# A change to a kernel

A Trainium2 kernel in Tile for eight cores. Each change is traced through the code before it is run; then its result is given, and at the end why.

## The inputs

From the reference program:

~~~python
D_MODEL = 2048
BATCH = 1
SEQ = 512
DEPTH = 2
N_MIXERS = 2
N_FOX_LAYERS = (DEPTH + 1) // 2
N_RET_LAYERS = DEPTH // 2
FOX_HEAD_DIM = 128
FOX_HEADS = D_MODEL // FOX_HEAD_DIM
FOX_WIDTH = FOX_HEADS * FOX_HEAD_DIM
FOX_BLOCK = 128
FOX_IN_COLS = 4 * FOX_WIDTH + FOX_HEADS
RET_QK_DIM = 256
RET_HEADS = D_MODEL // RET_QK_DIM
RET_V_DIM = 2 * RET_QK_DIM
RET_QK_WIDTH = RET_HEADS * RET_QK_DIM
RET_V_WIDTH = RET_HEADS * RET_V_DIM
RET_CHUNK = 128
RET_IN_COLS = 2 * RET_QK_WIDTH + 2 * RET_V_WIDTH
ROPE_BASE = 10000.0
LN_EPS = 1e-5
GN_EPS = 1e-6
QK_EPS = 1e-6
DEEPNORM_ALPHA = (2.0 * DEPTH) ** 0.25
DEEPNORM_BETA = (8.0 * DEPTH) ** -0.25
kernel_name = "fox_retnet_interleaved_deepnorm"
_drawn_inputs = setup_float32
def setup_float32(seed: int = 0) -> dict:
    key = jax.random.key(0)
    ks = jax.random.split(key, 10)
    std_in = D_MODEL ** -0.5
    fox_col_scale = jnp.ones((FOX_IN_COLS,), jnp.float32).at[2 * FOX_WIDTH:3 * FOX_WIDTH].set(DEEPNORM_BETA)
    ret_col_scale = jnp.ones((RET_IN_COLS,), jnp.float32).at[
        2 * RET_QK_WIDTH:2 * RET_QK_WIDTH + RET_V_WIDTH].set(DEEPNORM_BETA)
    x = jax.random.normal(ks[0], (BATCH, SEQ, D_MODEL), jnp.float32)
    fox_w_in = jax.random.normal(ks[1], (N_FOX_LAYERS, D_MODEL, FOX_IN_COLS), jnp.float32) * std_in * fox_col_scale
    fox_b_f = 3.0 + 0.5 * jax.random.normal(ks[2], (N_FOX_LAYERS, FOX_HEADS), jnp.float32)
    fox_q_gain = 1.0 + 0.02 * jax.random.normal(ks[3], (N_FOX_LAYERS, FOX_HEAD_DIM), jnp.float32)
    fox_k_gain = 1.0 + 0.02 * jax.random.normal(ks[4], (N_FOX_LAYERS, FOX_HEAD_DIM), jnp.float32)
    fox_w_out = (jax.random.normal(ks[5], (N_FOX_LAYERS, FOX_WIDTH, D_MODEL), jnp.float32)
                 * (FOX_WIDTH ** -0.5) * DEEPNORM_BETA)
    ret_w_in = jax.random.normal(ks[6], (N_RET_LAYERS, D_MODEL, RET_IN_COLS), jnp.float32) * std_in * ret_col_scale
    ret_w_out = (jax.random.normal(ks[7], (N_RET_LAYERS, RET_V_WIDTH, D_MODEL), jnp.float32)
                 * (RET_V_WIDTH ** -0.5) * DEEPNORM_BETA)
    ln_gain = 1.0 + 0.02 * jax.random.normal(ks[8], (DEPTH, D_MODEL), jnp.float32)
    ln_bias = 0.02 * jax.random.normal(ks[9], (DEPTH, D_MODEL), jnp.float32)
    return {"x": x, "fox_w_in": fox_w_in, "fox_b_f": fox_b_f, "fox_q_gain": fox_q_gain,
            "fox_k_gain": fox_k_gain, "fox_w_out": fox_w_out, "ret_w_in": ret_w_in,
            "ret_w_out": ret_w_out, "ln_gain": ln_gain, "ln_bias": ln_bias}
def setup_float32(seed=0):
    import zlib
    import numpy as np
    out = dict(_drawn_inputs(seed))
    spreads = {}
    factors = {'fox_b_f': 55.256, 'fox_q_gain': 31.324, 'fox_k_gain': 87.062}
    for name, (base, spread) in spreads.items():
        noise = np.random.default_rng([zlib.crc32(name.encode()), seed]).standard_normal(out[name].shape)
        drawn = base * np.exp(spread * noise) if base else spread * noise
        out[name] = __import__('jax').numpy.asarray(drawn.astype(out[name].dtype))
    for name, factor in factors.items():
        out[name] = (out[name] * factor).astype(out[name].dtype)
    return out
def setup_inputs():
    return {k: jnp.asarray(v).astype(jnp.bfloat16) for k, v in setup_float32(0).items()}
~~~

## The kernel

This version passes the check below. Parts that the changes do not touch are left out, as marked.

~~~python
from contextlib import ExitStack
import ml_dtypes
import numpy as np
import concourse.bass as bass
from concourse import mybir
F = mybir.ActivationFunctionType
A = mybir.AluOpType
X = mybir.AxisListType.X
BF = mybir.dt.bfloat16
F32 = mybir.dt.float32
FR = mybir.dt.float32r
ALPHA = 4.0 ** 0.25
AXES = ("core_a", "core_b", "hbm")
def input_shard_spec():
    return {
        "x": (None, None, AXES),
        "fox_w_out": (None, None, AXES),
        "ret_w_out": (None, AXES, None),
    }
def _tables():
    p = np.arange(128)
    ident = np.eye(128)
# ... lines 23 to 28 left out
    hsel[[1, 33], 128:256] = 1.0
    packed = np.concatenate([mask, selj, hsel], axis=1).astype(ml_dtypes.bfloat16)
    blk = (p[:, None] % 16 == p[None, :] % 16).astype(np.float32) / 2048
    f32pack = np.concatenate([ident.astype(np.float32), blk], axis=1)
    inv = 10000.0 ** (-np.arange(0, 256, 2, dtype=np.float64) / 256)
    ang = (np.arange(512, dtype=np.float32)[None, :] * inv.astype(np.float32)[:, None]).astype(np.float64)
    cs = np.stack([np.cos(ang), np.sin(ang)], axis=1).astype(np.float32)
    lg = np.log1p(-np.exp2(-5.0 - np.arange(8)))
    d = np.arange(512)[None, :] - p[:, None]
    dec = np.where(d >= 0, np.exp(np.maximum(d, 0)[None] * lg[:, None, None]), 0.0) / 16.0
    return ident.astype(ml_dtypes.bfloat16), packed, f32pack, cs, dec.reshape(8 * 128, 512).astype(np.float32)
class Later:
    def __init__(self):
        self.q = []
    def add(self, ns, fn):
        self.q.append([ns, fn])
    def tick(self, ns):
        for e in self.q:
            e[0] -= ns
        due = [e for e in self.q if e[0] <= 0]
        self.q = [e for e in self.q if e[0] > 0]
        for e in due:
            e[1]()
    def flush(self):
        self.tick(1e9)
later = Later()
def _weave(main, side):
    for need in side:
        while need > 0:
            got = next(main, None)
            if got is None:
                break
            later.tick(got)
            need -= got
    return main
def _mix(main, side):
    for need in side:
        yield 500
        while need > 0:
            got = next(main, None)
            if got is None:
                break
            need -= got
            yield got
    yield from main
def _drain(gen):
    for got in gen:
        later.tick(got)
def kernel(tc, ins, outs):
    E = mybir.EngineType
    later.q.clear()
    with tc.manual_schedule(engines={E.PE, E.Activation, E.DVE}):
        _kernel(tc, ins, outs)
def _kernel(tc, ins, outs):
    nc = tc.nc
    PE, ACT, DVE, POOL, SP = nc.tensor, nc.scalar, nc.vector, nc.gpsimd, nc.sync
# ... lines 85 to 91 left out
    SYNC = mybir.DependencyInfo(mybir.DependencyClass.Sync, mybir.DependencyReason.DATA)
    loads = []
    def load(dst, src, depth=2):
        i = SP.dma_start(out=dst, in_=src)
        if len(loads) >= depth:
            tc.add_manual_dep(i.ins, loads[-depth].ins.name, SYNC, reason="paced loads")
        loads.append(i)
        return i
    GROUPS = [list(range(8))]
    with ExitStack() as es:
        cp = es.enter_context(tc.sbuf_pool(name="const", bufs=1))
        wp = es.enter_context(tc.sbuf_pool(name="work", bufs=2))
# ... lines 104 to 111 left out
        def acc(shape=(128, 512), dt=F32):
            return pacc.tile(list(shape), dt, name="acc")
        def sc(shape=(128, 512), dt=F32):
            return psc.tile(list(shape), dt, name="sc")
        def tr(shape=(128, 512), dt=BF):
            return ptr.tile(list(shape), dt, name="tr")
        def sm(shape=(128, 512), dt=F32):
            return psm.tile(list(shape), dt, name="sm")
        def flat(t):
            return t[:].rearrange("p a b -> p (a b)")
        wf = fwp.tile([128, 16, 4, 256], BF, name="wf")
        xT = [fp.tile([128, 8, 2, 256], BF, name=f"xT{b}") for b in range(2)]
        yT = [fp.tile([128, 8, 2, 256], BF, name=f"yT{b}") for b in range(2)]
        x4 = fp.tile([128, 4, 256], BF, name="x4")
        xv = ins["x"][0].rearrange("(k p) c -> p k c", p=128)
        identt = cp.tile([128, 128], BF, name="ident")
        ident = identt[:]
        SP.dma_start(out=x4[:, 0:2, :], in_=xv[:, 0:2, :])
        ACT.dma_start(out=ident, in_=ident_d[:])
        ACT.preload_act_table_set("natural_log_exp_and_others")
        pid = SP.partition_id()
        wcol = bass.ds(pid * 256, 256)
        wi4 = ins["fox_w_in"][0][:, 0:8192].rearrange("(k p) (g c) -> k p g c", p=128, g=4)
        KS = list(range(0, 16, 2)) + list(range(1, 16, 2))
        wff = fp.tile([128, 16, 2], BF, name="wff")
        wfl = {}
        def load_wf(ns, depth=5):
            for n in ns:
                kk = KS[n]
                wfl[kk] = load(wf[:, kk, :, :], wi4[kk][:, :, wcol], depth=depth)
        load_wf(range(4))
        SP.dma_start(out=x4[:, 2:4, :], in_=xv[:, 2:4, :])
        dum = wp.tile([128, 512], BF, name="dum", tag="dum", bufs=1)
        DVE.memset(dum[:], 0.0)
        pk = cp.tile([128, 512], BF, name="pk")
        cmask, selj, hselb = pk[:, 0:128], pk[0:8, 128:256], pk[0:34, 256:512]
        fpk = cp.tile([128, 256], F32, name="fpk")
        identf, blkf = fpk[:, 0:128], fpk[:, 128:256]
        gqb = cp.tile([128, 2], BF, name="gqb")
        gqk = cp.tile([128, 1], F32, name="gqk")
        bfl = cp.tile([2, 1], BF, name="bfl")
        bff = cp.tile([2, 1], F32, name="bff")
        lgb = cp.tile([128, 2, 2], BF, name="lgb")
        lg = cp.tile([128, 2, 2], F32, name="lg")
        hsel = cp.tile([34, 256], FR, name="hsel")
        identr = cp.tile([128, 128], FR, name="identr")
        def load_small():
            apid = ACT.partition_id()
            i = ACT.dma_start(out=pk[:], in_=packed_d[:])
            tc.add_manual_dep(i.ins, wfl[KS[7]].ins.name, SYNC, reason="paced loads")
            ACT.dma_start(out=fpk[:], in_=f32_d[:])
            for i, nm in enumerate(("fox_q_gain", "fox_k_gain")):
                ACT.dma_start(out=gqb[:, i:i + 1], in_=ins[nm][0].rearrange("(p o) -> p o", o=1))
            ACT.dma_start(out=bfl[:], in_=ins["fox_b_f"].rearrange("o h -> h o")[bass.ds(apid * 2, 2), :])
            for i, nm in enumerate(("ln_gain", "ln_bias")):
                ACT.dma_start(out=lgb[:, i, :], in_=ins[nm][0, bass.ds(apid * 256, 256)].rearrange("(t p) -> p t", p=128))
        def prep_small():
            DVE.tensor_copy(bff[:], bfl[:])
            DVE.tensor_copy(hsel[:], hselb)
            DVE.tensor_copy(identr[:], ident)
            DVE.scalar_tensor_tensor(gqk[:], gqb[:, 0:1], 128.0 ** -0.5, gqb[:, 1:2], A.mult, A.mult)
            DVE.tensor_scalar(gqk[:], gqk[:], 128.0, None, A.mult)
            DVE.tensor_copy(lg[:], lgb[:])
        def const_col(v, name):
            t = cp.tile([128, 1], F32, name=name)
            DVE.memset(t[:], v)
            return t
        c_rms = const_col(128.0 * 1e-6, "c_rms")
        c_ln = const_col(1e-5, "c_ln")
        c_gn = const_col(1e-6, "c_gn")
        ones = cp.tile([128, 128], F32, name="ones")
        DVE.memset(ones[:], 1.0)
        onesr = cp.tile([128, 128], FR, name="onesr")
        DVE.tensor_copy(onesr[:], ones[:])
        wo = cp.tile([128, 16, 256], BF, name="wo")
        wr = cp.tile([128, 16, 2, 256], BF, name="wr")
        wv = cp.tile([128, 16, 512], BF, name="wv")
        cst = cp.tile([128, 2, 512], F32, name="cst")
        dec = cp.tile([128, 512], F32, name="dec")
        g2 = cp.tile([128, 2, 256], F32, name="g2")
        g2l = cp.tile([8, 2, 256], BF, name="g2l")
# ... lines 193 to 195 left out
        def load_rest():
            for k in range(0, 16, 4):
                load(wo[:, k:k + 4, :], wov[:, k:k + 4, :])
            load(cst[:], cs_d[:])
            for g in range(2):
                for k in range(0, 16, 4):
                    load(wr[:, k:k + 4, g, :], rw[:, k:k + 4, g * 2048:(g + 1) * 2048][:, :, wcol])
            for k in range(0, 16, 2):
                load(wv[:, k:k + 2, :], rw[:, k:k + 2, 4096:8192][:, :, vcol])
            load(dec[:], dec_d[bass.ds(pid * 128, 128), :])
            for i, nm in enumerate(("ln_gain", "ln_bias")):
                load(g2l[:, i, :], ins[nm][1].rearrange("(j f) -> j f", j=8))
        hT = [cp.tile([128, 8, 2, 256], BF, name=f"hT{b}") for b in range(2)]
        st = [cp.tile([128, 8, 4], F32, name=f"st{b}") for b in range(2)]
        hr = [cp.tile([128, 256], BF, name=f"hr{q}") for q in range(4)]
        class Exchange:
            def __init__(self, cc):
                self.cc, self.it = cc, iter(cc.sems)
            def __call__(self, dst, src, after=None, **kw):
                s = next(self.it)
                inc = self.cc.remote_dma_broadcast_einops(dst, src, remote_sem=s, **kw)
                if after is not None:
                    tc.add_manual_dep(self.cc.last_trigger.ins, after.ins.name, SYNC, reason="send order")
                self.cc.wait_inc(s, inc, acquire=[dst])
        def chain(*gens):
            for g in gens:
                yield from g
        xo = [fp.tile([128, 2, 256], BF, name=f"xo{b}") for b in range(2)]
        qT = [fp.tile([128, 2, 256], FR, name=f"qT{b}") for b in range(2)]
        kT = [fp.tile([128, 2, 256], FR, name=f"kT{b}") for b in range(2)]
        sg = [fp.tile([128, 2, 256], BF, name=f"sg{b}") for b in range(2)]
        vf = [fp.tile([128, 2, 256], BF, name=f"vf{b}") for b in range(2)]
        cb = [fp.tile([2, 256], F32, name=f"cb{b}") for b in range(2)]
        ch = [fp.tile([34, 256], FR, name=f"ch{b}") for b in range(2)]
        hown = [cp.tile([128, 2, 256], BF, name=f"ho{b}") for b in range(2)]
        rq = [cp.tile([128, 2, 256], BF, name="rq0")]
        rk = [cp.tile([128, 2, 256], BF, name="rk0")]
        rv = [cp.tile([128, 2, 512], BF, name="rv0")]
        rg = [cp.tile([128, 4, 256], BF, name="rg0")]
        for b in range(2):
            DVE.tensor_copy(ch[b][:], dum[0:34, 0:256])
        def silu1(src):
            hc = wp.tile([128, 512], F32, name="hc", tag="fa")
            DVE.tensor_scalar(hc[:], src, -40.0, None, A.max)
            return hc
        def silu2(dst, hc):
            e = wp.tile([128, 512], F32, name="sgm", tag="fb")
            ACT.activation(e[:], hc[:], F.Exp, scale=-1.0)
            ACT.activation(e[:], e[:], F.Ln, bias=1.0)
            ACT.activation(e[:], e[:], F.Exp, scale=-1.0)
            later.add(1600, lambda: DVE.tensor_tensor(dst, hc[:], e[:], A.mult))
        def silu(dst, src):
            silu2(dst, silu1(src))
        def x_in(b, xchg, after=None):
            t = tr([128, 2, 256])
            for kt in range(2):
                for r in range(2):
                    PE.transpose(t[:, kt, r * 128:(r + 1) * 128], x4[:, 2 * b + r, kt * 128:(kt + 1) * 128], ident)
                if b == 0:
                    DVE.tensor_copy(xo[b][:, kt, :], t[:, kt, :])
                    xchg(xT[b][:, :, kt, :], xo[b][:, kt, :], repeat="R p f -> S p R f")
            if b == 1:
                DVE.tensor_copy(xo[b][:], t[:])
                xchg(xT[b][:], xo[b][:], after=after, repeat="R p k f -> S p R k f")
        def xk(b, kk):
            return xT[b][:, kk // 2, kk % 2, :]
        pf = [None, None]
        def fox_f(b):
            p = sm([128, 2, 2])
            for r in range(2):
                for n, kk in enumerate(KS):
                    PE.matmul(p[:, r, :], xk(b, kk)[:, r * 128:(r + 1) * 128], wff[:, kk, :],
                              start=n == 0, stop=n == 15)
            fs = wp.tile([128, 2, 2], F32, name="fs")
            DVE.tensor_copy(fs[:], p[:])
            pf[b] = fs
        def fox_gate_cum(b):
            pt = sm([2, 256])
            for r in range(2):
                PE.matmul(pt[:, r * 128:(r + 1) * 128], pf[b][:, r, :], identf, start=True, stop=True)
            zb = wp.tile([2, 256], F32, name="zb", bufs=1)
            DVE.tensor_scalar(zb[:], pt[:], bff[:], None, A.add)
            az = wp.tile([2, 256], F32, name="az", bufs=1)
            ACT.activation(az[:], zb[:], F.Abs)
            ACT.activation(az[:], az[:], F.Exp, scale=-1.0)
            ACT.activation(az[:], az[:], F.Ln, bias=1.0)
            later.add(900, lambda: fox_cum(b, zb, az))
        def fox_cum(b, zb, az):
            lf = wp.tile([2, 256], F32, name="lf", bufs=1)
            DVE.scalar_tensor_tensor(lf[:], zb[:], 0.0, az[:], A.min, A.subtract)
            DVE.tensor_tensor_scan(cb[b][:], ones[0:2, 0:1].to_broadcast([2, 256]), lf[:],
                                   0.0 if b == 0 else cb[0][:, 255:256], A.mult, A.add)
            DVE.tensor_scalar(ch[b][0:2, :], cb[b][:], -1.0, None, A.mult)
            DVE.scalar_tensor_tensor(ch[b][32:34, :], cb[b][:], -1.0, ch[b][0:2, :].bitcast(F32), A.mult, A.subtract)
        def fox_norm1(a):
            sq = wp.tile([128, 512], FR, name="sq", tag="fc")
            ACT.activation(sq[:], flat(a), F.Square)
            return sq
        def fox_norm2(a, sq, dst, gain):
            ss = sc()
            PE.matmul(ss[:], onesr[:], sq[:], start=True, stop=True)
            rs = wp.tile([128, 512], F32, name="rs", tag="fd")
            ACT.activation(rs[:], ss[:], F.Ln, bias=c_rms[:])
            ACT.activation(rs[:], rs[:], F.Exp, scale=-0.5)
            def mul():
                if gain is not None:
                    DVE.scalar_tensor_tensor(flat(dst), flat(a), gain[:], rs[:], A.mult, A.mult)
                else:
                    DVE.tensor_tensor(flat(dst), flat(a), rs[:], A.mult)
            later.add(1200, mul)
        def fox_projA():
            accs = [acc([128, 2, 256]) for _ in range(4)]
            for n, kk in enumerate(KS):
                s, e = n == 0, n == 15
                for g in (0, 1, 3):
                    for h in range(2):
                        PE.matmul(accs[g][:, h, :], wf[:, kk, g, h * 128:(h + 1) * 128], xk(0, kk),
                                  start=s and h == 0, stop=e and h == 1, skip_group_check=True)
                for r in range(2):
                    PE.matmul(accs[2][:, r, :], xk(0, kk)[:, r * 128:(r + 1) * 128], wf[:, kk, 2, :],
                              start=s and r == 0, stop=e and r == 1, skip_group_check=True)
                if n == 9:
                    x_in(1, c1x, after=wfl[KS[12]])
            return accs
        def fox_sideA(accs):
            sk = fox_norm1(accs[1])
            sq = fox_norm1(accs[0])
            hc = silu1(flat(accs[3]))
            fox_f(0)
            fox_gate_cum(0)
            yield 500
            fox_norm2(accs[1], sk, kT[0], None)
            fox_norm2(accs[0], sq, qT[0], gqk)
            ACT.activation(flat(vf[0]), flat(accs[2]), F.Copy)
            yield 3300
            later.flush()
            yield from fox_attn(0, lambda: silu2(flat(sg[0]), hc))
            yield 2500
            yield from fox_out(0)
        def fox_projB():
            b = 1
            for g in (1, 0):
                a = acc([128, 2, 256])
                for n, kk in enumerate(KS):
                    for h in range(2):
                        PE.matmul(a[:, h, :], wf[:, kk, g, h * 128:(h + 1) * 128], xk(b, kk),
                                  start=n == 0 and h == 0, stop=n == 15 and h == 1, skip_group_check=True)
                    yield 262
                sq = fox_norm1(a)
                if g == 1:
                    fox_f(b)
                    ka, ks = a, sq
                    yield 900
                else:
                    fox_norm2(ka, ks, kT[b], None)
                    fox_gate_cum(b)
                    qa, qs = a, sq
            a = acc([128, 2, 256])
            for r in range(2):
                for n, kk in enumerate(KS):
                    PE.matmul(a[:, r, :], xk(b, kk)[:, r * 128:(r + 1) * 128], wf[:, kk, 2, :],
                              start=n == 0, stop=n == 15)
                    yield 131
                if r == 0:
                    fox_norm2(qa, qs, qT[b], gqk)
            ACT.activation(flat(vf[b]), flat(a), F.Copy)
        def fox_gateB():
            b = 1
            a = acc([128, 2, 256])
            for h in range(2):
                for n, kk in enumerate(KS):
                    PE.matmul(a[:, h, :], wf[:, kk, 3, h * 128:(h + 1) * 128], xk(b, kk),
                              start=n == 0, stop=n == 15)
                    yield 131
            silu(flat(sg[b]), flat(a))
        def fox_attn(b, mid=None):
            yo = fp.tile([128, 2, 256], BF, name=f"yo{b}")
            prs, pts = {}, {}
            def S(qi, h):
                nk = (2 * b + qi + 1) * 128
                s = sc()
                lq = qT[b][:, h, qi * 128:(qi + 1) * 128]
                hs = hsel[:, h * 128:(h + 1) * 128]
                parts = [(bb, 256 * bb, min(256, nk - 256 * bb)) for bb in range(b + 1)]
                for bb, o, n in parts:
                    PE.matmul(s[:, o:o + n], lq, kT[bb][:, h, 0:n], start=bb == 0, stop=False, skip_group_check=True)
                for bb, o, n in parts:
                    PE.matmul(s[:, o:o + n], hs, ch[bb][:, 0:n], start=False, stop=False, skip_group_check=True)
                PE.matmul(s[:, nk - 128:nk], ident, cmask, start=False, stop=True, skip_group_check=True)
                nm = wp.tile([128, 1], F32, name="nm")
                DVE.tensor_reduce(nm[:], s[:, 0:nk], X, A.max, negate=True)
                pr = wp.tile([128, 512], BF, name="pr")
                su = wp.tile([128, 1], F32, name="su")
                ACT.activation(pr[:, 0:nk], s[:, 0:nk], F.Exp, bias=nm[:], accum_out=su[:])
                prs[qi, h] = pr, su
            def T(qi, h):
                nk = (2 * b + qi + 1) * 128
                pr, su = prs[qi, h]
                rc = wp.tile([128, 1], F32, name="rc")
                DVE.reciprocal(rc[:], su[:])
                DVE.tensor_scalar(pr[:, 0:nk], pr[:, 0:nk], rc[:], None, A.mult)
                t = tr()
                for kb in range(nk // 128):
                    PE.transpose(t[:, kb * 128:(kb + 1) * 128], pr[:, kb * 128:(kb + 1) * 128], ident)
                pt = wp.tile([128, 512], BF, name="pt")
                DVE.tensor_copy(pt[:, 0:nk], t[:, 0:nk])
                pts[qi, h] = pt
            def V(h):
                later.flush()
                po = sm([128, 2, 128])
                for qi in range(2):
                    nk = 2 * b + qi + 1
                    for kb in range(nk):
                        PE.matmul(po[:, qi, :], vf[kb // 2][:, kb % 2, h * 128:(h + 1) * 128],
                                  pts[qi, h][:, kb * 128:(kb + 1) * 128], start=kb == 0, stop=kb == nk - 1)
                DVE.tensor_tensor(yo[:, h, :], po[:].rearrange("p a b -> p (a b)"), sg[b][:, h, :], A.mult)
                c1x(yT[b][:, :, h, :], yo[:, h, :], repeat="R p f -> S p R f")
            later.flush()
            S(0, 0)
            yield 300
            S(1, 0)
            yield 900
            T(0, 0)
            S(0, 1)
            yield 500
            T(1, 0)
            S(1, 1)
            if mid is not None:
                mid()
# ... lines 425 to 432 left out
        def fox_out(b):
            a = acc([128, 2, 256])
            z = wp.tile([128, 2, 256], FR, name="z", bufs=1)
            zq = wp.tile([128, 2, 256], FR, name="zq", tag="fc")
            for half in range(2):
                for ct in range(2):
                    for r in range(8):
                        kk = 2 * r + half
                        PE.matmul(a[:, ct, :], wo[:, kk, ct * 128:(ct + 1) * 128], yT[b][:, r, half, :],
                                  start=half == 0 and ct == 0 and r == 0, stop=half == 1 and r == 7,
                                  skip_group_check=True)
                    if half == 1:
                        DVE.scalar_tensor_tensor(z[:, ct, :], xo[b][:, ct, :], ALPHA, a[:, ct, :], A.mult, A.add)
                        ACT.activation(zq[:, ct, :], z[:, ct, :].bitcast(F32), F.Square)
            yield 1000
            ps = sm([128, 4, 2])
            for r in range(2):
                for i, t in enumerate((z, zq)):
                    for ct in range(2):
                        PE.matmul(ps[:, r * 2 + i, :], t[:, ct, r * 128:(r + 1) * 128], onesr[:, 0:2],
                                  start=ct == 0, stop=ct == 1, skip_group_check=True)
            so = wp.tile([128, 4], F32, name="so")
            DVE.tensor_copy(so[:], ps[:, :, 0])
            c1x(st[b][:], so[:], repeat="R p f -> S p R f")
            yield 2200
            s1 = wp.tile([128, 4], F32, name="s1")
            DVE.tensor_reduce(s1[:], st[b][:].rearrange("p r s -> p s r"), X, A.add)
            mr = wp.tile([128, 2, 2], F32, name="mr")
            s1v = s1[:].rearrange("p (r s) -> p r s", s=2)
            DVE.tensor_scalar(mr[:, 0, :], s1v[:, :, 0], -1.0 / 2048, None, A.mult)
            m2 = wp.tile([128, 2], F32, name="m2")
            DVE.tensor_tensor(m2[:], mr[:, 0, :], mr[:, 0, :], A.mult)
            DVE.scalar_tensor_tensor(m2[:], s1v[:, :, 1], 1.0 / 2048, m2[:], A.mult, A.subtract)
            ACT.activation(m2[:], m2[:], F.Ln, bias=c_ln[:])
            ACT.activation(mr[:, 1, :], m2[:], F.Exp, scale=-0.5)
            ms = []
            for i in range(2):
                for r in range(2):
                    m = wp.tile([128, 128], FR, name="mb", bufs=4)
                    DVE.tensor_scalar(m[:], ones[:], mr[:, i, r:r + 1], None, A.mult)
                    ms.append(m)
            yield 1200
            pb = sc([128, 2, 256])
            for i in range(2):
                for r in range(2):
                    PE.matmul(pb[:, i, r * 128:(r + 1) * 128], ms[2 * i + r][:], identr[:], start=True, stop=True)
            for ct in range(2):
                t1 = wp.tile([128, 256], F32, name="t1")
                DVE.tensor_tensor(t1[:], z[:, ct, :].bitcast(F32), pb[:, 0, :], A.add)
                DVE.scalar_tensor_tensor(t1[:], t1[:], lg[:, 0, ct:ct + 1], pb[:, 1, :], A.mult, A.mult)
                ACT.activation(hown[b][:, ct, :], t1[:], F.Identity, bias=lg[:, 1, ct:ct + 1])
                c1x(hT[b][:, :, ct, :], hown[b][:, ct, :], repeat="R p f -> S p R f")
        def residual(b):
            for r in range(2):
                t = tr([128, 256])
                for ct in range(2):
                    PE.transpose(t[:, ct * 128:(ct + 1) * 128], hown[b][:, ct, r * 128:(r + 1) * 128], ident)
                rs = wp.tile([128, 256], BF, name="rsd", bufs=4)
                DVE.tensor_scalar(rs[:], t[:], ALPHA, None, A.mult)
                c1x(hr[2 * b + r][:], rs[:], rearrange="R (S a) f -> S (R a) f")
        def hk(b, kk):
            return hT[b][:, kk // 2, kk % 2, :]
        def ret_qk(b):
            cs = cst[:, :, b * 256:(b + 1) * 256]
            for g, dst in ((0, rq[b]), (1, rk[b])):
# ... lines 498 to 503 left out
                ca = wp.tile([128, 2, 256], F32, name="ca", tag="fa")
                sa = wp.tile([128, 2, 256], F32, name="sa", tag="fb")
# ... lines 506 to 509 left out
        def ret_v(b):
            for r in range(2):
# ... lines 512 to 515 left out
                vs = wp.tile([128, 1], F32, name="vs")
                vt = wp.tile([128, 512], F32, name="vt", tag="fd")
                ACT.activation(vt[:], a[:], F.Copy, accum_out=vs[:])
                def centre(r=r, vs=vs, vt=vt):
                    DVE.tensor_scalar(vs[:], vs[:], -1.0 / 512, None, A.mult)
                    DVE.tensor_scalar(rv[b][:, r, :], vt[:], vs[:], None, A.add)
                later.add(600, centre)
        def ret_gate(b):
            for jj in range(2):
                a = acc([128, 2, 256])
                for i in range(2):
                    j = 2 * jj + i
                    for n, kk in enumerate(KS):
                        PE.matmul(a[:, i, :], wg[:, kk, j * 128:(j + 1) * 128], hk(b, kk), start=n == 0, stop=n == 15)
                        yield 131
                silu(rg[b][:, 2 * jj:2 * jj + 2, :].rearrange("p a b -> p (a b)"), flat(a))
        warm = sm()
        def keep_warm(n):
            for _ in range(n):
                PE.matmul(warm[:], dum[:, 0:128], dum[:], start=True, stop=True)
        keep_warm(4)
        shared = [t[:] for t in xT + yT + hT + st + hr]
        with tc.collective(replica_groups=GROUPS, shared_outs=shared, sems=17) as c1:
            c1x = Exchange(c1)
            x_in(0, c1x)
            keep_warm(8)
            load_wf(range(4, 5))
            tc.add_manual_dep(loads[-1].ins, c1.last_trigger.ins.name, SYNC, reason="load after send")
            load_wf(range(5, 10))
            load_small()
            load_wf(range(10, 16))
            load(wff[:], ins["fox_w_in"][0].rearrange("(k p) c -> p k c", p=128)[:, :, 8192:8208][:, :, bass.ds(pid * 2, 2)])
            load_rest()
            accs = fox_projA()
            prep_small()
            main = chain(fox_projB(), _mix(fox_gateB(), chain([3000], fox_attn(1))))
            _drain(_weave(main, fox_sideA(accs)))
            wctx.__exit__(None, None, None)
            rwp = es.enter_context(tc.sbuf_pool(name="retw", bufs=1, side="right", reuse_waits="tile"))
            wg = rwp.tile([128, 16, 512], BF, name="wg")
            w2 = rwp.tile([128, 4, 2048], BF, name="w2")
            for k in range(0, 16, 2):
                load(wg[:, k:k + 2, :], rw[:, k:k + 2, 8192:12288][:, :, vcol])
                if k == 0:
                    tc.add_manual_dep(loads[-1].ins, c1.last_trigger.ins.name, SYNC, reason="load after send")
            w2v = ins["ret_w_out"][0].rearrange("(j p) c -> p j c", p=128)
            for j in range(4):
                load(w2[:, j, :], w2v[:, j, :])
            def sideB():
                yield 4500
                yield from fox_out(1)
                yield 6000
                residual(0)
                yield 3000
                residual(1)
            _drain(_weave(chain(ret_qk(0), ret_v(0), ret_gate(0)), sideB()))
        fctx.__exit__(None, None, None)
        rp = es.enter_context(tc.sbuf_pool(name="ret", bufs=1, reuse_waits="tile"))
        rec = [rp.tile([128, 8, 256], BF, name=f"rec{q}") for q in range(4)]
        fin = [rp.tile([128, 2048], BF, name=f"fin{q}") for q in range(4)]
        rq.append(rp.tile([128, 2, 256], BF, name="rq1"))
        rk.append(rp.tile([128, 2, 256], BF, name="rk1"))
        rv.append(rp.tile([128, 2, 512], BF, name="rv1"))
        rg.append(rp.tile([128, 4, 256], BF, name="rg1"))
        def ret_scores(b, ss):
            for kb in range(2 * b + 2):
                q0 = max(0, kb * 128 - b * 256)
                s = sc([128, 256])
                for i in range(2):
                    PE.matmul(s[:, q0:256], rk[kb // 2][:, i, (kb % 2) * 128:(kb % 2 + 1) * 128],
                              rq[b][:, i, q0:256], start=i == 0, stop=i == 1)
                d0 = b * 256 + q0 - kb * 128
                sb = wp.tile([128, 256], BF, name="sb", bufs=4)
                DVE.tensor_tensor(sb[:, q0:256], s[:, q0:256], dec[:, d0:d0 + 256 - q0], A.mult)
                ss.append((sb, q0))
                yield 500
        def ret_pv(b, ss, res):
            later.flush()
            yr = rp.tile([128, 4, 256], BF, name="yr", bufs=2)
            sqs = []
            for jj in range(2):
# ... lines 597 to 603 left out
                sq = wp.tile([128, 2, 256], FR, name="rsq", tag="fc")
# ... lines 605 to 613 left out
            rstd = wp.tile([128, 2], F32, name="rstd")
# ... lines 615 to 617 left out
        def ret_out(b, r, res):
            q = 2 * b + r
            yr, rstd = res
            pt = rp.tile([128, 2048], BF, name="part", bufs=2)
# ... lines 622 to 637 left out
        def ret_ln(q):
            s2 = wp.tile([128, 2], F32, name="s2")
            zz = wp.tile([128, 256], F32, name="zz")
            jk = wp.tile([128, 256], F32, name="jk")
# ... lines 642 to 650 left out
            mv = wp.tile([128, 2], F32, name="mv")
            DVE.tensor_copy(mv[:], p2[:])
            m2 = wp.tile([128, 1], F32, name="m22")
# ... lines 654 to 657 left out
            fo = wp.tile([128, 256], BF, name="fo")
# ... lines 659 to 669 left out
            def side0():
                yield 1000
                ss = []
                yield from ret_scores(0, ss)
                yield 800
                yield from ret_pv(0, ss, r0)
# ... lines 676 to 691 left out
~~~

## The check

Each version is built for the chip and then run in the instruction-level simulator with its race detector on. The run must end, and the outputs must be finite and agree with the reference within bounds. A version can fail by a data race, a semaphore race, a deadlock, NaN or inf, wrong values, a read of memory that it has not written, or a refusal by the build. The simulator fills memory that was never written with NaN and refuses most reads of bytes that still belong to an earlier tile. Tile gives a tile its slot at its first write; tiles of one tag take their slots in the order in which the code first writes them, while other ready work may be reordered; a deadlock over slots is found when the kernel is built.

## Change 1, to the kernel above

~~~diff
--- before.py
+++ after.py
@@ -29,7 +29,7 @@
     hsel[[1, 33], 128:256] = 1.0
     packed = np.concatenate([mask, selj, hsel], axis=1).astype(ml_dtypes.bfloat16)
     blk = (p[:, None] % 16 == p[None, :] % 16).astype(np.float32) / 2048
-    f32pack = np.concatenate([ident.astype(np.float32), blk], axis=1)
+    f32pack = np.concatenate([np.triu(np.ones((128, 128))), np.ones((128, 128)), blk], axis=1).astype(np.float32)
     inv = 10000.0 ** (-np.arange(0, 256, 2, dtype=np.float64) / 256)
     ang = (np.arange(512, dtype=np.float32)[None, :] * inv.astype(np.float32)[:, None]).astype(np.float64)
     cs = np.stack([np.cos(ang), np.sin(ang)], axis=1).astype(np.float32)
@@ -91,7 +91,7 @@
     dec_d = nc.inline_tensor(dec_np, name="decay_tab")
     SYNC = mybir.DependencyInfo(mybir.DependencyClass.Sync, mybir.DependencyReason.DATA)
     loads = []
-    def load(dst, src, depth=2):
+    def load(dst, src, depth=3):
         i = SP.dma_start(out=dst, in_=src)
         if len(loads) >= depth:
             tc.add_manual_dep(i.ins, loads[-depth].ins.name, SYNC, reason="paced loads")
@@ -126,7 +126,7 @@
         xv = ins["x"][0].rearrange("(k p) c -> p k c", p=128)
         identt = cp.tile([128, 128], BF, name="ident")
         ident = identt[:]
-        SP.dma_start(out=x4[:, 0:2, :], in_=xv[:, 0:2, :])
+        ACT.dma_start(out=x4[:, 0:2, :], in_=xv[:, 0:2, :])
         ACT.dma_start(out=ident, in_=ident_d[:])
         ACT.preload_act_table_set("natural_log_exp_and_others")
         pid = SP.partition_id()
@@ -145,12 +145,13 @@
         DVE.memset(dum[:], 0.0)
         pk = cp.tile([128, 512], BF, name="pk")
         cmask, selj, hselb = pk[:, 0:128], pk[0:8, 128:256], pk[0:34, 256:512]
-        fpk = cp.tile([128, 256], F32, name="fpk")
-        identf, blkf = fpk[:, 0:128], fpk[:, 128:256]
+        fpk = cp.tile([128, 384], F32, name="fpk")
+        tri, blkf = fpk[:, 0:256], fpk[:, 256:384]
+        ones = fpk[:, 128:256]
         gqb = cp.tile([128, 2], BF, name="gqb")
         gqk = cp.tile([128, 1], F32, name="gqk")
-        bfl = cp.tile([2, 1], BF, name="bfl")
-        bff = cp.tile([2, 1], F32, name="bff")
+        bfl = cp.tile([128, 2], BF, name="bfl")
+        bff = cp.tile([128, 2, 2], F32, name="bff")
         lgb = cp.tile([128, 2, 2], BF, name="lgb")
         lg = cp.tile([128, 2, 2], F32, name="lg")
         hsel = cp.tile([34, 256], FR, name="hsel")
@@ -162,13 +163,15 @@
             ACT.dma_start(out=fpk[:], in_=f32_d[:])
             for i, nm in enumerate(("fox_q_gain", "fox_k_gain")):
                 ACT.dma_start(out=gqb[:, i:i + 1], in_=ins[nm][0].rearrange("(p o) -> p o", o=1))
-            ACT.dma_start(out=bfl[:], in_=ins["fox_b_f"].rearrange("o h -> h o")[bass.ds(apid * 2, 2), :])
+            ACT.dma_start(out=bfl[:], in_=ins["fox_b_f"][0:1, bass.ds(apid * 2, 2)].to_broadcast([128, 2]))
             for i, nm in enumerate(("ln_gain", "ln_bias")):
                 ACT.dma_start(out=lgb[:, i, :], in_=ins[nm][0, bass.ds(apid * 256, 256)].rearrange("(t p) -> p t", p=128))
         def prep_small():
-            DVE.tensor_copy(bff[:], bfl[:])
+            for r in range(2):
+                DVE.tensor_copy(bff[:, r, :], bfl[:])
             DVE.tensor_copy(hsel[:], hselb)
             DVE.tensor_copy(identr[:], ident)
+            DVE.tensor_copy(onesr[:], ones)
             DVE.scalar_tensor_tensor(gqk[:], gqb[:, 0:1], 128.0 ** -0.5, gqb[:, 1:2], A.mult, A.mult)
             DVE.tensor_scalar(gqk[:], gqk[:], 128.0, None, A.mult)
             DVE.tensor_copy(lg[:], lgb[:])
@@ -179,10 +182,7 @@
         c_rms = const_col(128.0 * 1e-6, "c_rms")
         c_ln = const_col(1e-5, "c_ln")
         c_gn = const_col(1e-6, "c_gn")
-        ones = cp.tile([128, 128], F32, name="ones")
-        DVE.memset(ones[:], 1.0)
         onesr = cp.tile([128, 128], FR, name="onesr")
-        DVE.tensor_copy(onesr[:], ones[:])
         wo = cp.tile([128, 16, 256], BF, name="wo")
         wr = cp.tile([128, 16, 2, 256], BF, name="wr")
         wv = cp.tile([128, 16, 512], BF, name="wv")
@@ -238,6 +238,15 @@
             hc = wp.tile([128, 512], F32, name="hc", tag="fa")
             DVE.tensor_scalar(hc[:], src, -40.0, None, A.max)
             return hc
+        def silu_steps(dst, hc):
+            e = wp.tile([128, 512], F32, name="sgm", tag="fb")
+            ACT.activation(e[:], hc[:], F.Exp, scale=-1.0)
+            yield
+            ACT.activation(e[:], e[:], F.Ln, bias=1.0)
+            yield
+            ACT.activation(e[:], e[:], F.Exp, scale=-1.0)
+            yield
+            DVE.tensor_tensor(dst, hc[:], e[:], A.mult)
         def silu2(dst, hc):
             e = wp.tile([128, 512], F32, name="sgm", tag="fb")
             ACT.activation(e[:], hc[:], F.Exp, scale=-1.0)
@@ -247,62 +256,64 @@
         def silu(dst, src):
             silu2(dst, silu1(src))
         def x_in(b, xchg, after=None):
+            if b == 0:
+                for kt, t in enumerate((tr([128, 256]), sc([128, 256], BF))):
+                    for r in range(2):
+                        PE.transpose(t[:, r * 128:(r + 1) * 128], x4[:, r, kt * 128:(kt + 1) * 128], ident)
+                    DVE.tensor_copy(xo[b][:, kt, :], t[:])
+                    xchg(xT[b][:, :, kt, :], xo[b][:, kt, :], repeat="R p f -> S p R f")
+                return
             t = tr([128, 2, 256])
             for kt in range(2):
                 for r in range(2):
                     PE.transpose(t[:, kt, r * 128:(r + 1) * 128], x4[:, 2 * b + r, kt * 128:(kt + 1) * 128], ident)
-                if b == 0:
-                    DVE.tensor_copy(xo[b][:, kt, :], t[:, kt, :])
-                    xchg(xT[b][:, :, kt, :], xo[b][:, kt, :], repeat="R p f -> S p R f")
-            if b == 1:
-                DVE.tensor_copy(xo[b][:], t[:])
-                xchg(xT[b][:], xo[b][:], after=after, repeat="R p k f -> S p R k f")
+            DVE.tensor_copy(xo[b][:], t[:])
+            xchg(xT[b][:], xo[b][:], after=after, repeat="R p k f -> S p R k f")
         def xk(b, kk):
             return xT[b][:, kk // 2, kk % 2, :]
         pf = [None, None]
-        def fox_f(b):
-            p = sm([128, 2, 2])
+        def fox_f_step(b, p, n, kk):
             for r in range(2):
-                for n, kk in enumerate(KS):
-                    PE.matmul(p[:, r, :], xk(b, kk)[:, r * 128:(r + 1) * 128], wff[:, kk, :],
-                              start=n == 0, stop=n == 15)
-            fs = wp.tile([128, 2, 2], F32, name="fs")
-            DVE.tensor_copy(fs[:], p[:])
-            pf[b] = fs
-        def fox_gate_cum(b):
-            pt = sm([2, 256])
-            for r in range(2):
-                PE.matmul(pt[:, r * 128:(r + 1) * 128], pf[b][:, r, :], identf, start=True, stop=True)
-            zb = wp.tile([2, 256], F32, name="zb", bufs=1)
-            DVE.tensor_scalar(zb[:], pt[:], bff[:], None, A.add)
-            az = wp.tile([2, 256], F32, name="az", bufs=1)
-            ACT.activation(az[:], zb[:], F.Abs)
-            ACT.activation(az[:], az[:], F.Exp, scale=-1.0)
+                PE.matmul(p[:, r, :], xk(b, kk)[:, r * 128:(r + 1) * 128], wff[:, kk, :],
+                          start=n == 0 and r == 0, stop=n == 15, skip_group_check=True)
+        def fox_logf(b, p):
+            zb = wp.tile([128, 2, 2], F32, name="zb", bufs=1)
+            DVE.tensor_tensor(zb[:], p[:], bff[:], A.add)
+            az = wp.tile([128, 2, 2], F32, name="az", bufs=1)
+            DVE.scalar_tensor_tensor(az[:], zb[:], -1.0, zb[:], A.mult, A.min)
+            ACT.activation(az[:], az[:], F.Exp)
             ACT.activation(az[:], az[:], F.Ln, bias=1.0)
-            later.add(900, lambda: fox_cum(b, zb, az))
-        def fox_cum(b, zb, az):
-            lf = wp.tile([2, 256], F32, name="lf", bufs=1)
+            lf = wp.tile([128, 2, 2], F32, name="lf")
             DVE.scalar_tensor_tensor(lf[:], zb[:], 0.0, az[:], A.min, A.subtract)
-            DVE.tensor_tensor_scan(cb[b][:], ones[0:2, 0:1].to_broadcast([2, 256]), lf[:],
-                                   0.0 if b == 0 else cb[0][:, 255:256], A.mult, A.add)
+            return lf
+        def fox_cum(b, lf):
+            pt = sc([2, 256])
+            PE.matmul(pt[:], lf[:, 0, :], tri, start=True, stop=False, skip_group_check=True)
+            PE.matmul(pt[:, 128:256], lf[:, 1, :], tri[:, 0:128], start=False, stop=True, skip_group_check=True)
+            prev = 0.0 if b == 0 else cb[0][:, 255:256]
+            DVE.tensor_scalar(cb[b][:], pt[:], prev, None, A.add)
             DVE.tensor_scalar(ch[b][0:2, :], cb[b][:], -1.0, None, A.mult)
             DVE.scalar_tensor_tensor(ch[b][32:34, :], cb[b][:], -1.0, ch[b][0:2, :].bitcast(F32), A.mult, A.subtract)
         def fox_norm1(a):
             sq = wp.tile([128, 512], FR, name="sq", tag="fc")
             ACT.activation(sq[:], flat(a), F.Square)
             return sq
-        def fox_norm2(a, sq, dst, gain):
+        def fox_ss(sq):
             ss = sc()
             PE.matmul(ss[:], onesr[:], sq[:], start=True, stop=True)
             rs = wp.tile([128, 512], F32, name="rs", tag="fd")
-            ACT.activation(rs[:], ss[:], F.Ln, bias=c_rms[:])
-            ACT.activation(rs[:], rs[:], F.Exp, scale=-0.5)
+            return ss, rs
+        def fox_norm2(a, ssrs, dst, gain, h, delay=600):
+            ss, rs = ssrs
+            cols = slice(h * 256, (h + 1) * 256)
+            ACT.activation(rs[:, cols], ss[:, cols], F.Ln, bias=c_rms[:])
+            ACT.activation(rs[:, cols], rs[:, cols], F.Exp, scale=-0.5)
             def mul():
                 if gain is not None:
-                    DVE.scalar_tensor_tensor(flat(dst), flat(a), gain[:], rs[:], A.mult, A.mult)
+                    DVE.scalar_tensor_tensor(dst[:, h, :], a[:, h, :], gain[:], rs[:, cols], A.mult, A.mult)
                 else:
-                    DVE.tensor_tensor(flat(dst), flat(a), rs[:], A.mult)
-            later.add(1200, mul)
+                    DVE.tensor_tensor(dst[:, h, :], a[:, h, :], rs[:, cols], A.mult)
+            later.add(delay, mul)
         def fox_projA():
             accs = [acc([128, 2, 256]) for _ in range(4)]
             for n, kk in enumerate(KS):
@@ -314,50 +325,68 @@
                 for r in range(2):
                     PE.matmul(accs[2][:, r, :], xk(0, kk)[:, r * 128:(r + 1) * 128], wf[:, kk, 2, :],
                               start=s and r == 0, stop=e and r == 1, skip_group_check=True)
-                if n == 9:
-                    x_in(1, c1x, after=wfl[KS[12]])
+                if n == 10:
+                    x_in(1, c1x, after=wfl[KS[14]])
             return accs
         def fox_sideA(accs):
             sk = fox_norm1(accs[1])
             sq = fox_norm1(accs[0])
             hc = silu1(flat(accs[3]))
-            fox_f(0)
-            fox_gate_cum(0)
+            pf = sm([128, 2, 2])
+            for n, kk in enumerate(KS):
+                fox_f_step(0, pf, n, kk)
+            lf = fox_logf(0, pf)
+            yield 300
+            sk = fox_ss(sk)
+            sq = fox_ss(sq)
             yield 500
-            fox_norm2(accs[1], sk, kT[0], None)
-            fox_norm2(accs[0], sq, qT[0], gqk)
+            fox_cum(0, lf)
+            for h in range(2):
+                fox_norm2(accs[1], sk, kT[0], None, h)
+                fox_norm2(accs[0], sq, qT[0], gqk, h)
+            yield 1500
+            later.flush()
             ACT.activation(flat(vf[0]), flat(accs[2]), F.Copy)
-            yield 3300
-            later.flush()
-            yield from fox_attn(0, lambda: silu2(flat(sg[0]), hc))
+            sgm = silu_steps(flat(sg[0]), hc)
+            yield from fox_attn(0, lambda: next(sgm, None))
             yield 2500
             yield from fox_out(0)
+        bnorm = []
         def fox_projB():
             b = 1
-            for g in (1, 0):
-                a = acc([128, 2, 256])
-                for n, kk in enumerate(KS):
+            pf = sm([128, 2, 2])
+            ka = acc([128, 2, 256])
+            for n, kk in enumerate(KS):
+                for h in range(2):
+                    PE.matmul(ka[:, h, :], wf[:, kk, 1, h * 128:(h + 1) * 128], xk(b, kk),
+                              start=n == 0 and h == 0, stop=n == 15 and h == 1, skip_group_check=True)
+                for m in (2 * n, 2 * n + 1):
+                    if m < 16:
+                        fox_f_step(b, pf, m, KS[m])
+                if n == 8:
+                    lf = fox_logf(b, pf)
+                yield 262 if n > 7 else 362
+            ksq = fox_norm1(ka)
+            qa = acc([128, 2, 256])
+            for n, kk in enumerate(KS):
+                for h in range(2):
+                    PE.matmul(qa[:, h, :], wf[:, kk, 0, h * 128:(h + 1) * 128], xk(b, kk),
+                              start=n == 0 and h == 0, stop=n == 15 and h == 1, skip_group_check=True)
+                yield 262
+                if n == 5:
+                    fox_cum(b, lf)
+                    ss = fox_ss(ksq)
                     for h in range(2):
-                        PE.matmul(a[:, h, :], wf[:, kk, g, h * 128:(h + 1) * 128], xk(b, kk),
-                                  start=n == 0 and h == 0, stop=n == 15 and h == 1, skip_group_check=True)
-                    yield 262
-                sq = fox_norm1(a)
-                if g == 1:
-                    fox_f(b)
-                    ka, ks = a, sq
-                    yield 900
-                else:
-                    fox_norm2(ka, ks, kT[b], None)
-                    fox_gate_cum(b)
-                    qa, qs = a, sq
+                        fox_norm2(ka, ss, kT[b], None, h)
+            bnorm.append((qa, fox_norm1(qa)))
+        def fox_vB():
+            b = 1
             a = acc([128, 2, 256])
             for r in range(2):
                 for n, kk in enumerate(KS):
                     PE.matmul(a[:, r, :], xk(b, kk)[:, r * 128:(r + 1) * 128], wf[:, kk, 2, :],
                               start=n == 0, stop=n == 15)
                     yield 131
-                if r == 0:
-                    fox_norm2(qa, qs, qT[b], gqk)
             ACT.activation(flat(vf[b]), flat(a), F.Copy)
         def fox_gateB():
             b = 1
@@ -368,7 +397,7 @@
                               start=n == 0, stop=n == 15)
                     yield 131
             silu(flat(sg[b]), flat(a))
-        def fox_attn(b, mid=None):
+        def fox_attn(b, mid=lambda: None):
             yo = fp.tile([128, 2, 256], BF, name=f"yo{b}")
             prs, pts = {}, {}
             def S(qi, h):
@@ -412,16 +441,18 @@
                 c1x(yT[b][:, :, h, :], yo[:, h, :], repeat="R p f -> S p R f")
             later.flush()
             S(0, 0)
+            mid()
             yield 300
             S(1, 0)
-            yield 900
+            mid()
+            yield 700
             T(0, 0)
             S(0, 1)
+            mid()
             yield 500
             T(1, 0)
             S(1, 1)
-            if mid is not None:
-                mid()
+            mid()
             yield 800
             V(0)
             yield 300
@@ -431,18 +462,17 @@
             yield 800
             V(1)
         def fox_out(b):
-            a = acc([128, 2, 256])
+            aa = [acc([128, 256]) for _ in range(2)]
             z = wp.tile([128, 2, 256], FR, name="z", bufs=1)
             zq = wp.tile([128, 2, 256], FR, name="zq", tag="fc")
             for half in range(2):
                 for ct in range(2):
                     for r in range(8):
                         kk = 2 * r + half
-                        PE.matmul(a[:, ct, :], wo[:, kk, ct * 128:(ct + 1) * 128], yT[b][:, r, half, :],
-                                  start=half == 0 and ct == 0 and r == 0, stop=half == 1 and r == 7,
-                                  skip_group_check=True)
+                        PE.matmul(aa[ct][:], wo[:, kk, ct * 128:(ct + 1) * 128], yT[b][:, r, half, :],
+                                  start=half == 0 and r == 0, stop=half == 1 and r == 7)
                     if half == 1:
-                        DVE.scalar_tensor_tensor(z[:, ct, :], xo[b][:, ct, :], ALPHA, a[:, ct, :], A.mult, A.add)
+                        DVE.scalar_tensor_tensor(z[:, ct, :], xo[b][:, ct, :], ALPHA, aa[ct][:], A.mult, A.add)
                         ACT.activation(zq[:, ct, :], z[:, ct, :].bitcast(F32), F.Square)
             yield 1000
             ps = sm([128, 4, 2])
@@ -469,7 +499,7 @@
             for i in range(2):
                 for r in range(2):
                     m = wp.tile([128, 128], FR, name="mb", bufs=4)
-                    DVE.tensor_scalar(m[:], ones[:], mr[:, i, r:r + 1], None, A.mult)
+                    DVE.tensor_scalar(m[:], ones, mr[:, i, r:r + 1], None, A.mult)
                     ms.append(m)
             yield 1200
             pb = sc([128, 2, 256])
@@ -529,6 +559,14 @@
                         PE.matmul(a[:, i, :], wg[:, kk, j * 128:(j + 1) * 128], hk(b, kk), start=n == 0, stop=n == 15)
                         yield 131
                 silu(rg[b][:, 2 * jj:2 * jj + 2, :].rearrange("p a b -> p (a b)"), flat(a))
+        def fox_attnB():
+            yield 700
+            qa, qsq = bnorm[0]
+            ss = fox_ss(qsq)
+            for h in range(2):
+                fox_norm2(qa, ss, qT[1], gqk, h)
+            yield 1600
+            yield from fox_attn(1)
         warm = sm()
         def keep_warm(n):
             for _ in range(n):
@@ -539,16 +577,14 @@
             c1x = Exchange(c1)
             x_in(0, c1x)
             keep_warm(8)
-            load_wf(range(4, 5))
-            tc.add_manual_dep(loads[-1].ins, c1.last_trigger.ins.name, SYNC, reason="load after send")
-            load_wf(range(5, 10))
+            load_wf(range(4, 10))
             load_small()
             load_wf(range(10, 16))
             load(wff[:], ins["fox_w_in"][0].rearrange("(k p) c -> p k c", p=128)[:, :, 8192:8208][:, :, bass.ds(pid * 2, 2)])
             load_rest()
             accs = fox_projA()
             prep_small()
-            main = chain(fox_projB(), _mix(fox_gateB(), chain([3000], fox_attn(1))))
+            main = chain(fox_projB(), _mix(chain(fox_vB(), fox_gateB()), fox_attnB()))
             _drain(_weave(main, fox_sideA(accs)))
             wctx.__exit__(None, None, None)
             rwp = es.enter_context(tc.sbuf_pool(name="retw", bufs=1, side="right", reuse_waits="tile"))
@@ -556,8 +592,6 @@
             w2 = rwp.tile([128, 4, 2048], BF, name="w2")
             for k in range(0, 16, 2):
                 load(wg[:, k:k + 2, :], rw[:, k:k + 2, 8192:12288][:, :, vcol])
-                if k == 0:
-                    tc.add_manual_dep(loads[-1].ins, c1.last_trigger.ins.name, SYNC, reason="load after send")
             w2v = ins["ret_w_out"][0].rearrange("(j p) c -> p j c", p=128)
             for j in range(4):
                 load(w2[:, j, :], w2v[:, j, :])
~~~

### Trace

1. Hunks in order.
 - `f32pack` becomes triangle, ones, `blk`: 384 columns.
 - `load` default depth 2 to 3; the first `x4` DMA moves from SP to ACT.
 - `fpk` [128,384]; `tri`, `blkf` and `ones` are views of it; `bfl` [128,2] and `bff` [128,2,2].
 - `bfl` loaded by a broadcast; `onesr` written in `prep_small`; the `ones` memset goes.
 - `silu_steps` added (tags `fa`, `fb`).
 - `x_in(0)` uses one `tr` and one `sc` tile.
 - `fox_f`, `fox_gate_cum` and the scan become `fox_f_step`, `fox_logf` and a matmul `fox_cum` (tags `sm`, `sc`).
 - `fox_norm2` split per half, with `fox_ss`.
 - `x_in(1)` at n == 10; `fox_sideA` reordered; `fox_projB` loses V, which goes to `fox_vB`.
 - `fox_attn` calls `mid()` four times.
 - `fox_out` uses two `acc` tiles.
 - `fox_attnB` added; `main` remixes `fox_vB`, `fox_gateB`, `fox_attnB`.
 - Two "load after send" edges removed.

2. Constants. Does `ones` have a writer before use? `ACT.dma_start(out=fpk[:], in_=f32_d[:])` in `load_small` writes it. `DVE.tensor_copy(onesr[:], ones)` runs in `prep_small`, which is called before `_drain(_weave(main, fox_sideA(accs)))`. Every printed reader of `onesr` and `ones` comes later. `blkf` is columns 256:384, matching the concatenation. `identf` has no printed reader left; omitted lines cannot be judged. Space: `fpk` grows by 512 bytes per partition, the `ones` tile of 512 bytes goes. Closed.

3. Bias. `bff[:, r, :]` holds this core's two heads on every partition, from `[0:1, bass.ds(apid * 2, 2)]`. `p[:, r, :]` has tokens on partitions and heads in the last dim, so the shapes agree. A DMA source may repeat elements, per the Trainium skill's DMA page. Closed.

4. Is `fox_cum` right? `lf[:, 0, :]` is [128,2] and `tri` is [128,256], so columns 0:128 get prefix sums of the first block and 128:256 its total. The second matmul adds the prefix of `lf[:, 1, :]` with start=False, onto bits that the first set. Column 255 is the whole sum and serves as `prev`. `az` = min(-z, z) = -|z|, then Exp and Ln(1+e): log-sigmoid follows. `DVE.tensor_tensor(zb[:], p[:], bff[:], A.add)` has a single PSUM input. In `fox_f_step` only n=0, r=0 has start, so r=1 finds its bits clear and overwrites, as the Trainium skill's PSUM page describes. Closed.

5. Could the `sc` slots block? In `fox_sideA` two `ss` tiles are live when `fox_cum` takes a third `sc`. The slot count is in omitted lines. If it is two, PE waits for the ACT `Ln` reads of the first `ss`. Those ACT instructions need only the finished `ss` matmuls, `c_rms` and two free `fd` slots, and nothing from `pt`. No cycle forms.

6. `sm`: projB's `pf` is live from n=0 to `fox_logf` at n == 8. `fox_sideA` yields 300, 500 and 1500 before attention, and steps of 362 give 1 + 2 + 5 = 8 steps, n=0..7. The first yield in `fox_attn(0)` brings n=8, ahead of `V(0)`. Closed.

7. `acc`: `ka` is written after `silu1` has read `accs[3]`. `accs[0]` and `accs[1]` are read by the muls that `later.flush()` emits after the 1500, before `qa`. `fox_out(0)` adds two tiles, read with no yield between. No cycle shows in printed lines.

8. `silu_steps` for b=0: the four `mid()` calls issue Exp, Ln, Exp, then the DVE multiply into `sg[0]`. The fourth stands after `S(1, 1)`, before `V(0)`. So `sg[0]` is written before its read.

9. Question: is `sg[1]` also written before `V(0)` of `fox_attn(1)` reads it? Its only writer is `silu(flat(sg[b]), flat(a))` at the end of `fox_gateB`, after 32 yields of 131. In the old `main`, `_mix` ran only `fox_gateB` against `chain([3000], fox_attn(1))`. The needs before `V(0)` were 3000 + 300 + 900 + 500 + 800 = 5500, above 32 * 131 = 4192. Hence the silu was issued, and its delayed multiply flushed by `later.flush()` at the head of `V`.

10. The new `_mix` main is `chain(fox_vB(), fox_gateB())`: 64 yields, 8384 in all. The side yields, before `V(0)`: 700, 1600, then 300, 700, 500, 800. In `_mix` each need is reduced only by `got` from the inner main; `yield 500` goes outward and advances nothing inside. Steps:
 - 700: 6 steps, total 6.
 - 1600: 13, total 19.
 - 300: 3, total 22.
 - 700: 6, total 28.
 - 500: 4, total 32.
 - 800: 7, total 39.
 `fox_vB` ends after 32 yields, and its `vf[1]` copy is issued on the 33rd `next`, so `vf[1]` is written. `fox_gateB` has made only 7 of 32 steps, so neither `silu1` nor `silu2` of `sg[1]` has been issued.

11. Can anything else supply the value? `fox_attn(1)` in `fox_attnB` passes no `mid`, so the default `lambda: None` does nothing. `later.flush()` in `V` runs only entries already queued; the silu multiply is not among them. `V(0)` then issues `DVE.tensor_tensor(yo[:, h, :], po[:]..., sg[b][:, h, :], A.mult)` with b=1. DVE is under `manual_schedule`, so the write that comes later in the code stays later. Tile derives dependencies from the order of accesses, so this read gets no edge to the later write. The omitted lines of `fox_attn` lie after the `yield 300` that follows `V(0)` and cannot add progress before it. The read is of a tile without any prior write, on every schedule.

12. Remaining places. Semaphores: 2 + 1 + 4 + 6 + 4 = 17 exchanges, matching `sems=17`. `x_in(1, c1x, after=wfl[KS[14]])` names a load issued earlier, and that load waits on no PE work. The removed edges paced loads; reuse of the `wf` space by `wg` is tracked by the pool. In `fox_out` each `aa[ct]` has its own start at half 0, r 0. These close.

13. Weighing: the gate for the second half is consumed about 25 steps of `fox_gateB` before it is issued, because V's projection was added to the same mix without longer needs. It is certain, and comes before any numeric comparison. The forecast is a read of the unwritten `sg[1]` by `V(0)`, refused or found as unwritten memory; NaN in the output would be the same fault seen later.

Verdict before the run: it reads memory that it has not written, or goes out of bounds (chance of passing: 4 in 100).

### Result

The version read memory that it had not written, or went out of bounds.

~~~text
concourse.bass_interp.WorkerFailure: Worker process crashed during simulation: 1 (exit code 1), 2 (exit code 1), 3 (exit code 1), 4 (exit code 1), 5 (exit code 1), 6 (exit code 1), 7 (exit code 1), 8 (exit code 1)
Worker 1 raised RuntimeError: Attempt to read data for sbuf tensor sg1_179 (id: 51) accessed memory that's uninitialized
(The other workers' errors are in this exception's `raised`, and on stderr.)
~~~

## Trying a fix

Steps 9 to 11 found this: the uninitialized tensor `sg1_179` is `sg[1]`, read by `V(0)` of `fox_attn(1)`. A repair must supply 65 inner `next` calls before `V(0)`; the wait in `fox_attnB` is chosen, since the waits in `fox_attn` also time b=0.

~~~diff
--- before.py
+++ after.py
@@ -566,5 +566,5 @@
             for h in range(2):
                 fox_norm2(qa, ss, qT[1], gqk, h)
-            yield 1600
+            yield 6000
             yield from fox_attn(1)
         warm = sm()
~~~

The needs 700, 6000, 300, 700, 500, 800 allow 6 + 46 + 3 + 6 + 4 + 7 = 72 calls, above 65. The silu is issued within the 500, and `later.flush()` in `V(0)` emits any multiply still pending before the read. Starting attention later adds no tile and no exchange, and the `qT[1]` multiplies are still emitted by ticks or the flush. A remaining risk is a race elsewhere in change 1 that the crash hid. Chance of passing: 85 in 100.

The patched version passed the check.

The run confirms that the longer wait closes the read; the patched version was not run on a chip. It cures the order. "must supply 65" holds for the chain as printed, not for each possible repair. `S(0, 0)` now starts after 52 calls, not 19, so some overlap of attention with both projections goes. The 72 calls leave 7 spare, and longer inner work would need a recount. The hunks were not tested singly.

## Why change 1 failed

The deciding rule comes from the code: DVE is in `manual_schedule`, so code order stands, and a multiply that the generator has not yet reached cannot precede the read. In the passing kernel only `fox_gateB` was mixed, against `chain([3000], fox_attn(1))`; its silu was issued within the 900 need. A chip would probably multiply by whatever bytes lie there and give wrong values (not run).

The trace in hindsight. The forecast was right, by the right cause. Step 10 decided it, with its counts recounted and correct; step 11 ruled out `mid` and the queue.

Step 7 is false in "the muls that `later.flush()` emits after the 1500": they carry delay 600, so `later.tick` issues them on the second 362 step inside the 1500 (724). They still precede `qa`.

Step 5 rested on a slot count in left-out lines, and step 12's "tracked by the pool" on left-out pool lines. The failing version reached the simulator, so its build had found no deadlock over slots, which settles step 5; its run stopped too early to settle step 12. The patched version keeps that code and passed the same check. No second fault showed.

To carry over. When work is added to a generator that a side generator advances by budgets, recount the steps taken before each consumer and check that the producer's last line, including its deferred write, has been issued by then.
